# A change to a kernel

A Trainium2 kernel in raw Bass. Each change is traced through the code before it is run; then its result is given, and at the end why.

## The inputs

From the reference program:

~~~python
D_MODEL = 2048
BATCH = 1
SEQ = 256
DEPTH = 1
CHUNK = 64
N_META = 16
HEAD_DIM = 128
SB_HEADS = 8
FOX_HEADS = 8
SB_WIDTH = SB_HEADS * HEAD_DIM
FOX_WIDTH = FOX_HEADS * HEAD_DIM
MIX_WIDTH = SB_WIDTH + FOX_WIDTH
C_IN = 3 * SB_WIDTH + 4 * FOX_WIDTH + FOX_HEADS
Q_BLOCK = 128
PEER_HEADS = 8
PEER_TOPK = 16
N_KEYS = 128
N_EXPERTS = N_KEYS * N_KEYS
D_KEY = 256
PEER_BLOCK = 128
EPS = 1e-6
N_ATTN_HEADS = 8
ATTN_WIDTH = N_ATTN_HEADS * HEAD_DIM
MOBA_BLOCK = 256
MOBA_TOPK = 3
Q_CHUNK = 32
ROPE_THETA = 10000.0
SSM_WIDTH = D_MODEL // 2
SSM_GROUP = 16
SSM_GROUPS = SSM_WIDTH // SSM_GROUP
SSM_STATE = 64
FFN_HIDDEN = 5632
CONV_WIDTH = 3
N_BRANCHES = 2
N_MOD = 6
IN_WIDTH = 3 * ATTN_WIDTH + SSM_WIDTH + N_BRANCHES * D_MODEL
NEG_INF = -1e30
_drawn_inputs = setup_inputs
def setup_inputs(seed=0):
    out = dict(first_inputs(seed))
    for name, value in second_inputs(seed + 1).items():
        if name != "x":
            out[name + "_2"] = value
    return out
def setup_inputs(seed=0):
    import zlib
    import numpy as np
    out = dict(_drawn_inputs(seed))
    spreads = {}
    factors = {'fox_q_gain': 4.75,
     'fox_k_gain': 5.353,
     'sb_out_gain': 2.991,
     'fox_out_gain': 4.491,
     'norm_ffn': 2.714,
     'b_mod_2': 7.94,
     'norm1_g_2': 8.0,
     'q_norm_g_2': 8.0,
     'k_norm_g_2': 8.0,
     'ssm_lambda_re_2': 64.0,
     'ssm_lambda_im_2': 64.0,
     'ssm_log_dt_2': 64.0,
     'ssm_b_re_2': 64.0,
     'ssm_b_im_2': 64.0,
     'ssm_c_re_2': 64.0,
     'ssm_c_im_2': 64.0,
     'w_glu_2': 3.336,
     'b_glu_2': 196.793,
     'norm2_g_2': 8.0,
     'conv_b_2': 33.473}
    for name, (base, spread) in spreads.items():
        noise = np.random.default_rng([zlib.crc32(name.encode()), seed]).standard_normal(out[name].shape)
        drawn = base * np.exp(spread * noise) if base else spread * noise
        out[name] = __import__('jax').numpy.asarray(drawn.astype(out[name].dtype))
    for name, factor in factors.items():
        out[name] = (out[name] * factor).astype(out[name].dtype)
    return out
~~~

## The kernel

This version passes the check below. Parts that the changes do not touch are left out, as marked.

~~~python
from contextlib import ExitStack, contextmanager
import numpy as np
import concourse.bass as bass
from concourse import mybir
F32 = mybir.dt.float32
F32R = mybir.dt.float32r
I32 = mybir.dt.int32
U32 = mybir.dt.uint32
ALU = mybir.AluOpType
ACT = mybir.ActivationFunctionType
AX = mybir.AxisListType
P = 128
SEQ = 256
META = 16
KEYS = META + SEQ
D = 2048
KC = D // P
HEADS = 8
RING = 4
HALF = 1024
PAIRS = 2
SCALE = float(P) ** -0.5
EPS = 1e-6
TOPK = 16
GATED = 68
BESIDE = 128 - GATED
N_SUB = 128
SLOTS = HEADS * TOPK
FFN = 5632
FC = FFN // P
N_MOD = 6
MOD_FIRST = 3
MOD_RING = 4
QK_ROUNDS = (0, 8, 2, 10, 4, 12, 6, 14)
SCAN, HEADS_AT = 5, 45
FOX_AT, SB_AT = 21, 26
MOD_EARLY = 2
EARLY = 2
NEG = -1e30
LOWEST = -3.0e38
ROUND = 12582912.0
INV_2PI = 0.15915494309189535
TWO_PI_PARTS = (6.28125, 2029 / 2.0**20, 2 * np.pi - 6.28125 - 2029 / 2.0**20)
PI_BELOW = 3.1415925
STREAM = [("w_in", 112), ("w_out", 32), ("w_query", 32), ("peer_u", 256), ("peer_v", 256), ("w_in_2", 128),
          ("w_glu", 8), ("w_attn_br", 16), ("w_ssm_br", 16), ("w_out_2", 32), ("w_up", 176), ("w_down", 88)]
FIRST = {}
_n = 0
for _name, _halves in STREAM:
    FIRST[_name] = _n
    _n += _halves
TOTAL = _n
SPLITS = {"h": 4, "merged": 8, "h2": 12, "h3": 16, "ys0": 17, "ya": 18, "ys": 20, "m2": 24, "h4": 28}
class Steps:
    def __init__(self, eng, sem):
        self.eng, self.sem, self.done, self.turn = eng, sem, 0, 0
    def link(self, ins):
        ins.then_inc(self.sem, 1)
        self.done += 1
        self.eng.wait_ge(self.sem, self.turn + self.done)
    @contextmanager
    def loop(self, turns, links, first=0):
        with self.eng.Fori(first, turns) as i:
            self.done -= first * links
            before, self.turn = self.done, i * links
            yield i
# ... lines 67 to 72 stand in the diff
    ctx = ExitStack()
    with ctx:
        def sb(name, shape, dt=F32):
            return ctx.enter_context(nc.sbuf_tensor(name, shape, dt))
        def sem(name):
            return ctx.enter_context(nc.semaphore(name))
        at = -(-nc.sbuf_base // 32) * 32
        arena = sb("arena", [P, 2 * KC * KEYS])
        hhi = nc.alloc_sbuf_tensor_at("hhi", [P, KC, KEYS], F32R, offset=at)
        hlo = nc.alloc_sbuf_tensor_at("hlo", [P, KC, KEYS], F32R, offset=at + KC * KEYS * 4)
        raw = sb("raw", [P, RING, HALF])
        whi = sb("whi", [P, PAIRS, HALF], F32R)
        wlo = sb("wlo", [P, PAIRS, HALF], F32R)
        at_big = -(-nc.sbuf_base // 32) * 32
        big = sb("big", [P, 128 * SEQ])
        ident = sb("ident", [P, P])
        ones = sb("ones", [P, P])
        scrap = sb("scrap", [P, SEQ])
        later = scrap[:, 0:P]
        wf = scrap[:, P:].rearrange("p (a b) -> p a b", a=KC)
        swap = sb("swap", [P, P])
        ramp = sb("ramp", [P, SEQ])
        onecol = sb("onecol", [P, 63])
        causal = sb("causal", [P, 2, KEYS])
        vecs = sb("vecs", [P, 240])
        mod = sb("mod", [P, N_MOD * KC])
        gmod = sb("gmod", [P, KC])
        rstd = sb("rstd", [P, 2, KEYS])
        small = sb("small", [P, 44])
        late = sb("late", [P, 768])
        picked = late[:, :].rearrange("p (a b) -> p a b", a=3)
        convw = late[:, 0:352].rearrange("p (a b) -> p a b", a=4)
        posi = late[:, 352:608].bitcast(I32)
        lamp = late[:, 608:768].rearrange("p (a b) -> p a b", a=5)
        small_t = sb("small_t", [P, 10, 16])
        up_base = small_t[:, 0, 0:4 * EARLY]
        small2 = sb("small2", [P, 2, 32])
        idx = sb("idx", [P, 3, 16], U32)
        PS = ctx.enter_context(nc.psum_tensor("PS", [P, 8, 512], F32))
        def region(start, *shape):
            n = 1
            for s in shape:
                n *= s
            assert start + n <= 128 * SEQ
            v = big[:, start:start + n]
            if len(shape) == 1:
                return v
            names = "abcd"[:len(shape)]
            return v.rearrange(f"p ({' '.join(names)}) -> p {' '.join(names)}",
                               **{k: s for k, s in zip(names, shape)})
# ... lines 123 to 161 left out
        rows_one = rstd[:, :, :].rearrange("p a b -> p (a b)")[:, 0:512].rearrange("p (t i) -> p t i", t=4)
# ... lines 163 to 167 left out
        lam_t = [rstd[:, 0, 32 * k:32 * k + 32] for k in range(4)]
        lam_sin, lam_sinh = rstd[:, 1, 0:32], rstd[:, 1, 32:64]
# ... lines 170 to 194 left out
        early = nc.alloc_sbuf_tensor_at("early", [P, 2, KC, KEYS], F32R, offset=at_big + 4 * 24 * SEQ)
        cva = region(B2, SEQ)
        cgt = region(B2 + 256, SEQ)
# ... lines 198 to 201 left out
        quarters_used = sem("quarters_used")
# ... lines 203 to 205 left out
        banks_free = sem("banks_free")
# ... lines 207 to 218 left out
        rstd_ready = sem("rstd_ready")
# ... lines 220 to 263 left out
        up_pre, up_silu, act_ready = (sem("up_" + n) for n in "pre silu ready".split())
        acc_copied_a, acc_copied_v, acc_turned = sem("acc_copied_a"), sem("acc_copied_v"), sem("acc_turned")
        early_hi, early_lo, h_gained, h_plain, up_scaled, up_shifted = (
            sem(n) for n in "early_hi early_lo h_gained h_plain up_scaled up_shifted".split())
# ... lines 268 to 286 left out
        def _(pool):
# ... lines 288 to 354 left out
            pool.wait_ge(rstd_ready, 4)
            for k in range(4):
                part = h2b[:, 4 * k:4 * k + 4, :]
                pool.wait_ge(h_gained, 4 * k + 4)
                pool.tensor_tensor(part, part, rstd[:, 0, 0:SEQ].unsqueeze(1).to_broadcast([P, 4, SEQ]), ALU.mult).then_inc(h_plain, 1)
        @block.tensor
        def _(pe):
# ... lines 362 to 391 left out
            def dense_turn(name, chunk0, width, g, after=None, inputs=None, halves=None):
                h0_ = FIRST[name]
                o = KEYS - width
                if True:
                    for c in range(4):
                        pe.wait_ge(banks_free, g * 4 + (chunk0 + c + 1))
                        for half in range(2):
                            for kc in range(8):
# ... lines 400 to 407 left out
                                if kc % 4 == 3:
                                    last.then_inc(quarters_used, 1)
                        if after is not None:
                            after(c)
            def dense_step(name, chunk0, c, inputs=None, width=SEQ):
# ... lines 413 to 415 left out
                for half in range(2):
                    for kc in range(8):
# ... lines 418 to 425 left out
                        if kc % 4 == 3:
                            last.then_inc(quarters_used, 1)
            def dense_half(name, chunk0, base, hi=hhi[:, :, META:], lo=hlo[:, :, META:], shift=0):
                h0_ = FIRST[name]
                with pe.Fori(0, dict(STREAM)[name] // 8) as g:
                    for c in range(8):
                        pe.wait_ge(banks_free, g * 8 + (chunk0 + c + 1))
                        for kc in range(8):
# ... lines 434 to 438 left out
                            if kc % 4 == 3:
                                last.then_inc(quarters_used, 1)
            def spread(name, turns, first, staged):
                h0_ = FIRST[name]
                def body(g, opening):
                    for b in range(4):
                        pe.wait_ge(stage_lo, g * 4 + (staged + b + 1))
                        for half in range(2):
                            if opening and b == 0 and half == 1:
                                pe.wait_ge(banks_free, 4 + 336 + 2 * FC)
                            for m in range(8):
# ... lines 450 to 456 left out
                                if m % 4 == 3:
                                    last.then_inc(quarters_used, 1)
# ... lines 459 to 462 left out
            def spread_tokens(name, turns, staged):
                h0_ = FIRST[name]
                def body(g, opening):
                    for b in range(4):
                        opens = opening and b == 0
                        pe.wait_ge(stage_lo, g * 4 + (staged + b + 1))
                        for half in range(2):
                            for q in range(2):
# ... lines 471 to 478 left out
                                last.then_inc(quarters_used, 1)
# ... lines 480 to 494 left out
            pe.matmul(PS[:, 6, 0:KEYS], ones[:, :], rstd[:, 1, :], start=True, stop=True).then_inc(sums, 1)
# ... lines 496 to 562 left out
            def beside_in(c):
# ... lines 564 to 577 left out
                if 18 <= c < 26:
                    h = c - 18
                    pe.wait_ge(qk_ready, 2 * h)
                    head_spread(8 + h, 6, rstd[:, 0, META:KEYS])
                    head_spread(h, 7, rstd[:, 0, 0:KEYS])
# ... lines 583 to 609 left out
            for n in range(KC):
                pe.wait_ge(banks_free, 56 + n + 1)
                for half in range(2):
                    hi, lo = (fox_hi, fox_lo) if half == 0 else (hhi[:, 0:8, META:], hlo[:, 0:8, META:])
                    for kc in range(8):
# ... lines 615 to 621 left out
                        if kc % 4 == 3:
                            last.then_inc(quarters_used, 1)
# ... lines 624 to 691 left out
            def spread_two(r):
# ... lines 693 to 696 left out
                for k in range(2):
                    n = QK_ROUNDS[r] + k
                    last = pe.matmul(PS[:, 7, k * SEQ:(k + 1) * SEQ], spread_of(n),
                                     rstd[:, 0, 0:SEQ], start=True, stop=True)
# ... lines 701 to 725 left out
                        for j in range(2):
                            last = pe.transpose(PS[:, 6 + b, j * SEQ + t * P:j * SEQ + (t + 1) * P],
                                                a2_p[g % 2][:, b, t, j * P:(j + 1) * P], ident[:, :])
                last.then_inc(ma_pt, 1)
            def values(g):
                pe.wait_ge(ma_ptc, g + 1)
                pe.wait_ge(ma_v, g + 1)
                for b in range(2):
                    for j in range(2):
                        last = pe.matmul(PS[:, 6, b * SEQ:(b + 1) * SEQ], a2_vn[g % 2][:, b, j * P:(j + 1) * P],
                                         a2_pt[g % 2][:, b, j, :], start=j == 0, stop=j == 1)
                last.then_inc(ma_out, 1)
            def beside_in_2(c):
                if c == 1:
                    pe.wait_ge(modw_used, N_MOD * KC + MOD_RING)
                if 1 <= c <= 6:
                    sum_mod(modlate.rearrange("p a b -> p (a b)"), 8 * (c - 1), 8 * c, 0, 7)
                n, k = divmod(c - SCAN, 5)
                if k == 4 and 0 <= n < 8:
                    read_out(n)
                if k == 3 and -1 <= n < 7:
                    project(n + 1)
                if c == 25:
                    pe.wait_ge(mod_added, 1)
                    pe.wait_ge(banks_free, 4 + 216 + 24)
                    head_sums([p2[:, 32 + n, :] for n in range(16)], SEQ, 7)
                if c >= 29 and c % 2 == 1 and c < 45:
                    spread_two((c - 29) // 2)
                for g in range(4):
                    b = HEADS_AT + 3 * g
                    if c == b - 2:
                        swap_two(2 * g)
                    if c == b:
                        swap_two(2 * g + 1)
                    if c == b + 1:
                        scores(g)
                    if c == b + 4:
                        turn_weights(g)
                    if c == b + 6:
                        values(g)
            for c in range(64):
                dense_step("w_in_2", 216, c, SPLITS["h2"] if c == 0 else None)
                beside_in_2(c)
            pe.wait_ge(in_ready, SPLITS["ys0"])
            dense_half("w_glu", 280, 0, ysh, ysl, 2)
            pe.wait_ge(in_ready, SPLITS["ya"])
            pe.wait_ge(banks_free, 4 + 288)
            dense_half("w_attn_br", 288, 8)
            pe.wait_ge(in_ready, SPLITS["ys"])
            dense_half("w_ssm_br", 304, 0)
            for g in range(4):
# ... lines 777 to 783 stand in the diff
                        pe.wait_ge(lo_ready, 2 * (RING + FIRST["w_up"] + 8 * g + 2 * c + half) + kc // 4 % 2 + 1)
                    if g == 0 and c == 0 and (kc == 0 or kc >= 12):
                        pe.wait_ge(early_lo, max(kc + 2, 13))
                    at_ = slice(kc % 8 * P, (kc % 8 + 1) * P)
                    last = three(PS[:, c, 0:SEQ + 2], whi[:, half, at_], wlo[:, half, at_], early[:, 0, kc, 0:SEQ + 2],
                                 early[:, 1, kc, 0:SEQ + 2], kc == 0, kc == KC - 1)
                    if kc % 4 == 3:
                        last.then_inc(quarters_used, 1)
            for g in range(EARLY):
                for c in range(4):
                    early_chunk(g, c)
                    if g == 0 and c == 0:
                        sum_squares(sqb, squares_end, added_end)
            dense_turn("w_up", 336, SEQ, EARLY, inputs=SPLITS["m2"])
            dense("w_up", 336, SEQ, (EARLY + 1, FC // 2))
            spread("w_down", FC // 4, True, N_SUB)
        @block.scalar
        def _(sc):
            s = Steps(sc, act_steps)
            f = sc.activation
            def split(g, first, n):
                for k in range(2):
                    m = first + n + k
                    sc.wait_ge(raw_in[m % RING], g * 32 + 16 * (m // RING + 1))
                    for q in range(2):
                        sc.wait_ge(quarters_used, g * 16 + (2 * m + q + 1))
                        f(whi[:, m % PAIRS, quarter(q)], raw[:, m % RING, quarter(q)], ACT.Copy).then_inc(hi_ready, 1)
            def copy_out(name, chunk0, tiles, at, dst, func, width):
                with sc.Fori(0, tiles // 4) as g:
                    for k in range(4):
                        split(g, FIRST[name] + 2 * at, 2 * k + 2)
                        sc.wait_ge(quarters_used, g * 16 + 2 * (PAIRS + FIRST[name] + 2 * (at + k + 1)))
                        f(dst(g * 4 + (at + k)), PS[:, k, 0:width], func).then_inc(banks_free, 1)
            def copy_squares(name, dst, squares_to, width, turns=(0, 4)):
                with sc.Fori(*turns) as g:
                    for k in range(4):
                        split(g, FIRST[name], 2 * k + 2)
                        sc.wait_ge(quarters_used, g * 16 + 2 * (PAIRS + FIRST[name] + 2 * (k + 1)))
                        f(dst(g * 4 + k), PS[:, k, 0:width], ACT.Copy)
                        f(squares_to(g * 4 + k), PS[:, k, 0:width], ACT.Square).then_inc(banks_free, 1)
            def head_root(turn, width):
                sc.wait_ge(head_var, turn + 1)
                f(rstd[:, 0, 0:width], rstd[:, 0, 0:width], ACT.Sqrt).then_inc(head_rstd, 1)
            def split_only(name, tiles):
                with sc.Fori(0, tiles // 4) as g:
                    for k in range(4):
                        split(g, FIRST[name], 2 * k + 2)
            def split_input(n, src, base, group, o, shift=None):
                for k in range(src.shape[1] // group):
                    sc.wait_ge(in_f32, n + k + 1)
                    if shift is not None:
                        for c in range(base + k * group, base + (k + 1) * group):
                            i = f(hhi[:, c, o:], src[:, c - base, :], ACT.Identity, bias=shift(c))
# ... lines 837 to 840 left out
            def spread_in(name, turns, of, staged, last, lead=0, of_lead=None, beside=None):
                def body(g, end, of, to=None):
                    for k in range(4):
                        if not (end and k == 3):
                            sc.wait_ge(quarters_used, g * 16 + 2 * (PAIRS + FIRST[name] + 2 * k))
# ... lines 846 to 864 left out
            def root(n):
                sc.wait_ge(var_ready, n)
                f(rstd[:, 0, :], rstd[:, 0, :], ACT.Sqrt).then_inc(rstd_ready, 1)
# ... lines 868 to 870 left out
            for m in range(2):
                sc.wait_ge(raw_in[m], 16)
                sc.wait_ge(quarters_used, 2 * m + 2)
# ... lines 874 to 878 left out
            def split_half(m):
                sc.wait_ge(raw_in[m % RING], 16 * (m // RING + 1))
                for q in range(2):
                    sc.wait_ge(quarters_used, 2 * m + q + 1)
                    f(whi[:, m % PAIRS, quarter(q)], raw[:, m % RING, quarter(q)], ACT.Copy).then_inc(hi_ready, 1)
            def beside_in(c):
                if c == 5:
                    sc.wait_ge(flog_in, 1)
                    s.link(f(logt, logf, ACT.Abs))
                    s.link(f(logt, logt, ACT.Exp, scale=-1.0))
                    f(logt, logt, ACT.Ln, bias=1.0).then_inc(flog_ln, 1)
# ... lines 890 to 894 left out
                for h in range(HEADS):
# ... lines 896 to 900 left out
                    if c == a + 2:
                        sc.wait_ge(fa_max, h + 1)
                        f(fox_P[:, 0:META + P], fox_P[:, 0:META + P], ACT.Exp, bias=small[:, 2:3], accum_out=small[:, 4:5])
                        f(fox_P[:, META + P:], fox_P[:, META + P:], ACT.Exp, bias=small[:, 3:4],
# ... lines 905 to 914 left out
                    if c == b + 1:
# ... lines 916 to 918 left out
                        s.link(f(sb_e, sb_e, ACT.Exp, scale=-1.0))
                        f(sb_e, sb_e, ACT.Ln, bias=1.0).then_inc(sb_soft, 1)
# ... lines 921 to 932 left out
                if c == 49:
                    sc.wait_ge(mvar, 1)
                    f(rstd[:, 0, 0:SEQ], rstd[:, 0, 0:SEQ], ACT.Sqrt).then_inc(mrstd, 1)
                if c == 53:
# ... lines 937 to 939 left out
                    f(rstd[:, 1, 0:SEQ], rstd[:, 1, 0:SEQ], ACT.Sqrt).then_inc(mrstd, 1)
            for c in range(56):
# ... lines 942 to 944 left out
                else:
# ... lines 946 to 948 left out
                    sc.wait_ge(quarters_used, 2 * (PAIRS + 2 * 55 + 1))
                    f(hhi[:, 0:8, META:], sb_y, ACT.Copy).then_inc(in_hi, 1)
                sc.wait_ge(quarters_used, 2 * (PAIRS + 2 * (c + 1)))
# ... lines 952 to 962 left out
                elif c % 3 == 0:
                    f(sb_q[:, h % 2, :], PS[:, c % 2, 0:SEQ], ACT.Copy, scale=SCALE).then_inc(banks_free, 1)
# ... lines 965 to 987 left out
            def gelus(g, start, k):
                split(g, FIRST["peer_u"] + 2 * start, 2 * k + 2)
                sc.wait_ge(quarters_used, g * 16 + 2 * (PAIRS + FIRST["peer_u"] + 2 * (start + k + 1)))
# ... lines 991 to 995 left out
            with sc.Fori(0, 16) as u:
# ... lines 997 to 1000 left out
                f(best, best, ACT.Exp, bias=small[:, 6:7], accum_out=small[:, 7:8]).then_inc(best_exp, 1)
# ... lines 1002 to 1004 left out
            for c in range(GATED, N_SUB):
# ... lines 1006 to 1008 left out
                for k in range(4):
                    i = f(rows_one[:, k, :], ramp[:, 0:P], ACT.Abs, scale=-1.0, bias=picked[:, 0, 4 * b + k:4 * b + k + 1])
                s.link(i)
                f(rows_one, rows_one, ACT.Relu, scale=-1.0, bias=1.0).then_inc(rows_hot, 1)
                split(0, FIRST["peer_u"], 2 * c + 2)
                sc.wait_ge(quarters_used, 2 * (PAIRS + FIRST["peer_u"] + 2 * (c + 1)))
# ... lines 1015 to 1019 left out
            sc.wait_ge(quarters_used, 2 * (PAIRS + FIRST["peer_v"]))
            for k in range(2):
                for t in range(4):
                    token = 4 * (BESIDE + k) + t
                    i = f(rows_end[:, k, t, :], ramp[:, 0:P], ACT.Abs, scale=-1.0, bias=picked[:, 0, token:token + 1])
                s.link(i)
                f(rows_end[:, k, :, :], rows_end[:, k, :, :], ACT.Relu, scale=-1.0, bias=1.0).then_inc(rows_hot, 1)
            sc.wait_ge(gates_used, 4 + SEQ // 4)
            def state_steps(g):
                if g == 4:
                    sc.wait_ge(x1_saved, 16)
                    sc.dma_start(convw, d["convw"]).then_inc(lam_in, 16)
# ... lines 1032 to 1036 left out
                elif g == 7:
# ... lines 1038 to 1040 left out
                    f(lam_sinh, lamp[:, 4, :], ACT.Sin, scale=0.5).then_inc(lam_c, 1)
            spread_in("peer_v", N_SUB // 4, lambda j: ga[:, j - 16, :], 0, False, 4, lambda j: ga[:, j + 112, :], state_steps)
            sc.wait_ge(modw_used, N_MOD * KC + MOD_RING)
            for q in range(4):
                sc.wait_ge(quarters_used, 2 * (PAIRS + FIRST["w_in_2"]) - 3 + q)
# ... lines 1046 to 1051 left out
            def turns(n):
                if n >= 2:
                    sc.wait_ge(s5_x, n - 1)
                for q in range(4):
                    i = f(s5_sin[n % 2][:, q, :], ramp[:, :], ACT.Copy, scale=lamp[:, 2, 4 * n + q:4 * n + q + 1])
                s.link(i)
                f(s5_cos[n % 2], s5_sin[n % 2], ACT.Copy, bias=ROUND).then_inc(s5_raw, 1)
            def sines(n, part):
                cos, sin = s5_cos[n % 2], s5_sin[n % 2]
                if part == 0:
                    sc.wait_ge(s5_angr, n + 1)
                    f(cos, sin, ACT.Sin, scale=PI_BELOW)
                    s.link(f(sin, sin, ACT.Sin, scale=-2 * PI_BELOW))
                else:
                    s.link(f(cos, cos, ACT.Square))
                    f(cos, cos, ACT.Copy, scale=-2.0, bias=1.0).then_inc(s5_sinr, 1)
            def beside_in_2(c):
                if c == 1:
# ... lines 1070 to 1072 left out
                    s.link(f(cosr, angr, ACT.Sin, scale=0.5))
# ... lines 1074 to 1086 left out
                for g in range(4):
                    b = HEADS_AT + 3 * g
                    if c == b + 3:
# ... lines 1090 to 1094 left out
                        for b in range(2):
                            for t in range(2):
                                k = 2 * b + t
                                i = f(a2_p[g % 2][:, b, t, :], a2_p[g % 2][:, b, t, :], ACT.Exp,
                                      bias=small_t[:, g % 2, 4 + k:5 + k], accum_out=small_t[:, g % 2, 8 + k:9 + k])
# ... lines 1100 to 1103 left out
            for c in range(64):
                beside_in_2(c)
                split(0, FIRST["w_in_2"], 2 * c + 2)
                sc.wait_ge(quarters_used, 2 * (PAIRS + FIRST["w_in_2"] + 2 * (c + 1)))
# ... lines 1108 to 1110 left out
                    sc.wait_ge(s5_y, 8)
                of = PS[:, c % 2, 0:SEQ]
                if c < 8 or c >= 24:
                    f(p2[:, 24 + c if c < 8 else c - 8 if c < 32 else c, :], of, ACT.Copy).then_inc(banks_free, 1)
                else:
                    f(p2[:, c - 8, :], of, ACT.Copy)
                    f(p2[:, 24 + c, :], of, ACT.Square).then_inc(banks_free, 1)
            split_input(SPLITS["ys0"], p2[:, 0:8, :], 8, 8, META)
            def open_gate(n):
                f(p2[:, 32 + n, :], p2[:, 32 + n, :], ACT.Sigmoid).then_inc(gates_open, 1)
            for k in range(8):
                if k % 2 == 0:
                    split(0, FIRST["w_glu"], k + 2)
                sc.wait_ge(quarters_used, 2 * (PAIRS + FIRST["w_glu"] + k + 1))
                f(glug[:, k, :], PS[:, (k + 2) % 4, 0:SEQ], ACT.Sigmoid,
                  bias=vecs[:, V_BGLU + k:V_BGLU + k + 1]).then_inc(banks_free, 1)
                if k >= 4:
                    open_gate(k - 4)
            for k in range(16):
                for n in (2 * k + 4, 2 * k + 5):
                    if n < 32:
                        open_gate(n)
                if k % 2 == 0:
                    split(0, FIRST["w_attn_br"], k + 2)
                if k in (4, 5):
                    part = slice(4 * (k - 4), 4 * (k - 4) + 4)
                    sc.wait_ge(in_f32, SPLITS["ya"] + k - 3)
                    f(hhi[:, part, META:], p2[:, 24 + 4 * (k - 4):28 + 4 * (k - 4), :], ACT.Copy).then_inc(in_hi, 1)
            def merged_high(q):
                sc.wait_ge(in_f32, SPLITS["ys"] + q + 1)
                to = hhi[:, 8 + 4 * q:12 + 4 * q, META:] if q < 2 else mhi[:, 4 * q - 8:4 * q - 4, :]
                f(to, h2b[:, 4 * q:4 * q + 4, :], ACT.Copy).then_inc(in_hi, 1)
            for k in range(8):
                if k in (2, 4, 6):
                    merged_high(k // 2 - 1)
                split(0, FIRST["w_ssm_br"], 2 * k + 2)
            merged_high(3)
            f(early[:, 0, :, SEQ:SEQ + 2], mod[:, 48:64].unsqueeze(2).to_broadcast([P, KC, 2]), ACT.Copy).then_inc(early_hi, 1)
            for c in range(KC):
                split(0, FIRST["w_out_2"], 2 * c + 2)
                sc.wait_ge(banks_free, 4 + 320 + c + 1)
                f(early[:, 0, c, 0:SEQ], x2[:, c, :], ACT.Copy, scale=gmod[:, c:c + 1]).then_inc(early_hi, 1)
                f(sqb[:, c, :], x2[:, c, :], ACT.Square).then_inc(squares_end, 1)
            def high_tiles(k):
                sc.wait_ge(h_plain, k + 1)
                for c in range(4 * k, 4 * k + 4):
                    i = f(hhi[:, c, META:], h2b[:, c, :], ACT.Identity, bias=mod[:, 48 + c:49 + c])
                i.then_inc(in_hi, 1)
            def up_turn(g, end=False, early=False):
                for k in range(4):
                    if end and k == 3:
# ... lines 1162 to 1180 stand in the diff
            for g in range(EARLY):
                up_turn(g, early=True)
            with sc.Fori(EARLY, 21) as g:
                up_turn(g)
            up_turn(21, True)
            sc.wait_ge(act_ready, FC + 1)
            spread_in("w_down", FC // 4, lambda j: act[:, j, :], N_SUB, True)
        @block.vector
        def _(dv):
            s = Steps(dv, dve_steps)
            link = s.link
            def move(to, of):
                return dv.tensor_scalar(to, of, 1.0, None, ALU.mult)
            def hold():
                dv.memset(small[:, 30:31], 0.0)
            def split(g, first, n):
                for k in range(2):
                    m = first + n + k
                    for q in range(2):
                        dv.wait_ge(hi_ready, g * 16 + (2 * m + q + 1))
                        dv.tensor_tensor(wlo[:, m % PAIRS, quarter(q)], raw[:, m % RING, quarter(q)],
                                         whi[:, m % PAIRS, quarter(q)], ALU.subtract).then_inc(lo_ready, 1)
            def split_one(m):
                for q in range(2):
                    dv.wait_ge(hi_ready, 2 * m + q + 1)
                    dv.tensor_tensor(wlo[:, m % PAIRS, quarter(q)], raw[:, m % RING, quarter(q)],
                                     whi[:, m % PAIRS, quarter(q)], ALU.subtract).then_inc(lo_ready, 1)
            def split_input(n, src, base, group, o):
                for k in range(src.shape[1] // group):
                    dv.wait_ge(in_hi, n + k + 1)
                    where = slice(base + k * group, base + (k + 1) * group)
                    dv.tensor_tensor(hlo[:, where, o:], src[:, k * group:(k + 1) * group, :], hhi[:, where, o:],
                                     ALU.subtract).then_inc(in_ready, 1)
            def spread_in(name, turns, of, staged, last, lead=0, of_lead=None, beside=None):
                def body(g, end, of, to=None, beside=None):
                    for k in range(4):
                        if not (end and k == 3):
                            dv.wait_ge(stage_hi, g * 4 + (staged + k + 2))
                            dv.tensor_tensor(hlo[:, (k + 1) % 2, META:],
                                             to if to is not None and k == 3 else of(g * 4 + (k + 1)), hhi[:, (k + 1) % 2, META:],
                                             ALU.subtract).then_inc(stage_lo, 1)
                        if not (end and last and k == 3):
                            split(g, FIRST[name], 2 * k + 2)
                        if beside is not None:
                            beside(g, k)
                if lead:
                    dv.wait_ge(stage_hi, staged + 1)
                    dv.tensor_tensor(hlo[:, 0, META:], of_lead(0), hhi[:, 0, META:], ALU.subtract).then_inc(stage_lo, 1)
                    with dv.Fori(0, lead - 1) as g:
                        body(g, False, of_lead)
                    body(lead - 1, False, of_lead, of(4 * lead))
# ... lines 1232 to 1238 left out
            def normalise(turn, width, x, h, group0, gain, shift=None, bank=7):
                o = KEYS - width
                dv.wait_ge(sums, turn)
                link(dv.tensor_scalar(rstd[:, 1, 0:width], PS[:, bank, 0:width], 1.0 / D, EPS, ALU.mult, ALU.add))
                dv.reciprocal(rstd[:, 0, 0:width], rstd[:, 1, 0:width]).then_inc(var_ready, 1)
# ... lines 1244 to 1250 left out
                dv.wait_ge(rstd_ready, turn)
# ... lines 1252 to 1260 left out
                for k in range(4):
                    for c in range(4 * k, 4 * k + 4):
                        i = dv.scalar_tensor_tensor(h[:, c, :], x[:, c, :], gain(c), rstd[:, 0, 0:width], ALU.mult, ALU.mult)
# ... lines 1264 to 1269 left out
            def head_variance(turn, width, bank=4):
                dv.wait_ge(head_sum, turn + 1)
                link(dv.tensor_scalar(rstd[:, 1, 0:width], PS[:, bank, 0:width], 1.0 / P, EPS, ALU.mult, ALU.add))
                dv.reciprocal(rstd[:, 0, 0:width], rstd[:, 1, 0:width]).then_inc(head_var, 1)
# ... lines 1274 to 1284 left out
            link(dv.memset(rstd[:, :, :], 1.0))
            dv.memset(small[:, 26:27], 0.0).then_inc(lo_ready, 2 * RING)
            dv.memset(gmod[:, 15:16], 0.0).then_inc(quarters_used, 2 * PAIRS)
            dv.memset(small[:, 27:28], 0.0).then_inc(banks_free, 4)
            dv.memset(small[:, 28:29], 0.0).then_inc(modw_used, MOD_RING)
            for n, one in enumerate((s5_gel, ma_free, ma_free, rot_done, act_ready)):
# ... lines 1291 to 1298 left out
            dv.tensor_scalar(rstd[:, 1, :], PS[:, 7, 0:KEYS], 1.0 / 32, None, ALU.mult).then_inc(sums_kept, 1)
# ... lines 1300 to 1309 left out
            def split_half(m):
                for q in range(2):
                    dv.wait_ge(hi_ready, 2 * m + q + 1)
                    dv.tensor_tensor(wlo[:, m % PAIRS, quarter(q)], raw[:, m % RING, quarter(q)],
                                     whi[:, m % PAIRS, quarter(q)], ALU.subtract).then_inc(lo_ready, 1)
            def one_variance(part, of):
                link(dv.tensor_scalar(rstd[:, part, 0:SEQ], of, 1.0 / 1024, EPS, ALU.mult, ALU.add))
                dv.reciprocal(rstd[:, part, 0:SEQ], rstd[:, part, 0:SEQ]).then_inc(mvar, 1)
# ... lines 1318 to 1344 left out
            def beside_in(c):
# ... lines 1346 to 1390 left out
                if c in (50, 51):
                    dv.wait_ge(mrstd, 1)
                    for n in range(4 * (c - 50), 4 * (c - 50) + 4):
                        i = dv.scalar_tensor_tensor(fox_y[:, n, :], fox_y[:, n, :], vec(V_FOXG + n), rstd[:, 0, 0:SEQ], ALU.mult, ALU.mult)
# ... lines 1395 to 1401 left out
                if c in (54, 55):
# ... lines 1403 to 1406 left out
                    for n in range(4 * (c - 54), 4 * (c - 54) + 4):
                        i = dv.scalar_tensor_tensor(sb_y[:, n, :], sb_y[:, n, :], vec(V_SBG + n), rstd[:, 1, 0:SEQ], ALU.mult, ALU.mult)
# ... lines 1409 to 1427 left out
            with dv.Fori(0, 4) as g:
                for k in range(4):
                    split(g, FIRST["w_out"], 2 * k + 2)
                    dv.wait_ge(quarters_used, g * 16 + 2 * (PAIRS + FIRST["w_out"] + 2 * (k + 1)))
# ... lines 1432 to 1529 left out
            dv.wait_ge(quarters_used, 2 * (PAIRS + FIRST["peer_v"]))
# ... lines 1531 to 1589 left out
            for q in range(4):
                dv.wait_ge(quarters_used, 2 * (PAIRS + FIRST["w_in_2"]) - 3 + q)
# ... lines 1592 to 1743 left out
            for k in range(16):
# ... lines 1745 to 1755 left out
                dv.wait_ge(quarters_used, 2 * (PAIRS + FIRST["w_attn_br"] + k + 1))
# ... lines 1757 to 1761 left out
                          for t, m in ((hhi, mhi), (hlo, mlo)))
                dv.wait_ge(in_hi, SPLITS["ys"] + q + 1)
                dv.tensor_tensor(lo, h2b[:, 4 * q:4 * q + 4, :], hi, ALU.subtract).then_inc(in_ready, 1)
            for k in range(16):
                if k % 2 == 0:
                    split(0, FIRST["w_ssm_br"], k + 2)
                if k in (6, 10, 14):
                    merged_low((k - 6) // 4)
                dv.wait_ge(quarters_used, 2 * (PAIRS + FIRST["w_ssm_br"] + k + 1))
                dv.wait_ge(gates_open, 16 + k + 1)
                dv.tensor_tensor(mtmp[:, k % 2, :], PS[:, k % 4, 0:SEQ], p2[:, 48 + k, :], ALU.mult).then_inc(banks_free, 1)
                dv.wait_ge(banks_free, 4 + 304 + k + 1)
                i = dv.tensor_tensor(h2b[:, k, :], h2b[:, k, :], mtmp[:, k % 2, :], ALU.add)
                if k % 4 == 3:
                    i.then_inc(in_f32, 1)
                    dv.wait_ge(in_f32, SPLITS["ys"] + k // 4 + 1)
                else:
                    link(i)
            merged_low(3)
            link(dv.scalar_tensor_tensor(gmod[:, :], mod[:, 64:80], 1.0, vecs[:, V_N2:V_N2 + KC], ALU.add, ALU.mult))
            dv.wait_ge(early_hi, 1)
            dv.tensor_tensor(early[:, 1, :, SEQ:SEQ + 2], mod[:, 48:64].unsqueeze(2).to_broadcast([P, KC, 2]),
                             early[:, 0, :, SEQ:SEQ + 2], ALU.subtract).then_inc(early_lo, 1)
            def early_low(c):
                dv.wait_ge(early_hi, c + 2)
                dv.scalar_tensor_tensor(early[:, 1, c, 0:SEQ], x2[:, c, :], gmod[:, c:c + 1], early[:, 0, c, 0:SEQ],
                                        ALU.mult, ALU.subtract).then_inc(early_lo, 1)
            for c in range(KC):
                split_one(FIRST["w_out_2"] + 2 * c + 2)
                if c > 0:
                    early_low(c - 1)
                split_one(FIRST["w_out_2"] + 2 * c + 3)
                dv.wait_ge(quarters_used, 2 * (PAIRS + FIRST["w_out_2"] + 2 * (c + 1)))
                dv.scalar_tensor_tensor(x2[:, c, :], PS[:, c % 4, 0:SEQ], mod[:, 32 + c:33 + c], x2[:, c, :],
                                        ALU.mult, ALU.add).then_inc(banks_free, 1)
            dv.wait_ge(banks_free, 4 + 336)
            early_low(KC - 1)
            def up_variance():
                dv.wait_ge(sums, 4)
                link(dv.tensor_scalar(rstd[:, 1, 0:SEQ], PS[:, 7, 0:SEQ], 1.0 / D, EPS, ALU.mult, ALU.add))
                dv.reciprocal(rstd[:, 0, 0:SEQ], rstd[:, 1, 0:SEQ]).then_inc(var_ready, 1)
            def low_tiles(k):
                dv.wait_ge(in_hi, SPLITS["m2"] + k + 1)
                for c in range(4 * k, 4 * k + 4):
                    i = dv.scalar_tensor_tensor(hlo[:, c, META:], h2b[:, c, :], mod[:, 48 + c:49 + c], hhi[:, c, META:],
                                                ALU.add, ALU.subtract)
                i.then_inc(in_ready, 1)
            def up_turn(g, end=False, early=False):
                for k in range(4):
                    if end and k == 3:
# ... lines 1812 to 1833 stand in the diff
                        dv.tensor_tensor(act[:, g * 2 + k // 2, :], cva, cgt, ALU.mult).then_inc(act_ready, 1)
            for g in range(EARLY):
                up_turn(g, early=True)
            with s.loop(21, 4, EARLY) as g:
                up_turn(g)
            up_turn(21, True)
            spread_in("w_down", FC // 4, lambda j: act[:, j, :], N_SUB, True)
            for q in range(4):
                dv.wait_ge(quarters_used, 2 * (PAIRS + TOTAL) - 3 + q)
                for c in range(4 * q, 4 * q + 4):
                    i = dv.scalar_tensor_tensor(x2[:, c, :], PS[:, (c // 2 + 4) % 8, (c % 2) * SEQ:(c % 2 + 1) * SEQ],
                                                mod[:, 80 + c:81 + c], x2[:, c, :], ALU.mult, ALU.add)
                i.then_inc(y_ready, 1)
INPUTS = ("x", "vecs", "convw", "w_f", "keys", "pos", "lam", "s5_b", "s5_c", "w_mod") + tuple(n for n, _ in STREAM)
def kernel(x, meta_tokens, norm_mix, w_in, b_forget, fox_q_gain, fox_k_gain, sb_out_gain, fox_out_gain, w_out,
           norm_ffn, peer_w_query, peer_sub_keys, peer_u, peer_v, c_2, positions_2, w_mod_2, b_mod_2, norm1_g_2,
           w_in_2, q_norm_g_2, k_norm_g_2, ssm_lambda_re_2, ssm_lambda_im_2, ssm_log_dt_2, ssm_b_re_2, ssm_b_im_2,
           ssm_c_re_2, ssm_c_im_2, ssm_d_2, w_glu_2, b_glu_2, w_attn_br_2, w_ssm_br_2, w_out_2, norm2_g_2, w_up_2,
           conv_w_2, conv_b_2, w_down_2):
    import concourse.bacc as bacc
    from concourse.bass_utils import run_bass_kernel_spmd
    def columns(v):
        return np.asarray(v).reshape(-1, P).T
    def chunks(w):
        w = np.asarray(w).reshape(w.shape[0] // HALF, 8, P, w.shape[-1] // P, P)
        return w.transpose(3, 0, 2, 1, 4).reshape(-1, P, HALF)
    def rows_of(w):
        return w.reshape(-1, P, 2, HALF).transpose(0, 2, 1, 3).reshape(-1, P, HALF)
    a = {}
    rows = np.concatenate([np.asarray(meta_tokens), np.asarray(x)[0]], axis=0)
    a["x"] = rows.reshape(KEYS, KC, P).transpose(2, 1, 0)
    half = P // 2
    freq = (np.float32(10000.0) ** (-np.arange(half, dtype=np.float32) / np.float32(half))).astype(np.float32)
    bf = np.zeros((P, 1), np.float32)
    bf[:HEADS, 0] = np.asarray(b_forget)[0]
    vecs = [columns(v) for v in (norm_mix, sb_out_gain, fox_out_gain, fox_q_gain, fox_k_gain, norm_ffn, norm1_g_2,
                                 q_norm_g_2, k_norm_g_2, ssm_d_2, b_glu_2, norm2_g_2, b_mod_2, c_2)]
    vecs += [np.concatenate([freq, freq])[:, None], bf, np.zeros((P, 26), np.float32)]
    a["vecs"] = np.concatenate(vecs, axis=1)
    taps = np.concatenate([np.asarray(conv_w_2)[0], np.asarray(conv_b_2)], axis=0)
    a["convw"] = taps.reshape(4, 2, FC, P).transpose(3, 0, 2, 1).reshape(P, 4, 2 * FC)
    w_all = np.asarray(w_in)[0]
    order = list(range(24, 48)) + [8 * r + h for h in range(8) for r in range(3)] + list(range(48, 56))
    a["w_in"] = chunks(w_all[:, :56 * P].reshape(D, 56, P)[:, order].reshape(D, 56 * P))
    a["w_f"] = w_all[:, 56 * P:].reshape(KC, P, HEADS).transpose(1, 0, 2)
    a["w_out"] = chunks(np.roll(np.asarray(w_out)[0], HALF, axis=0))
    a["w_query"] = chunks(np.asarray(peer_w_query)[0])
    a["keys"] = np.asarray(peer_sub_keys)[0].reshape(16 * N_SUB, P).T
    a["peer_u"] = np.asarray(peer_u)[0]
    a["peer_u"] = a["peer_u"].reshape(N_SUB, N_SUB, 2, 8, P).transpose(1, 2, 4, 3, 0).reshape(-1, P, HALF)
# ... lines 1884 to 1893 left out
    a["w_up"] = up.transpose(1, 0, 2, 3, 4).reshape(-1, P, HALF)
# ... lines 1895 to 1920 left out
~~~

## The check

Each version is built for the chip and then run in the instruction-level simulator with its race detector on. The run must end, and the outputs must be finite and agree with the reference within bounds. A version can fail by a data race, a semaphore race, a deadlock, NaN or inf, wrong values, a read of memory that it has not written, or a refusal by the build. The simulator fills memory that was never written with NaN and refuses most reads of bytes that still belong to an earlier tile.

## Change 1, to the kernel above

~~~diff
--- before.py
+++ after.py
@@ -67,6 +67,8 @@
             assert self.done - before == links, (self.done - before, links)
             self.turn = 0
             self.done = before + links * turns
+def early_of(early, g, k):
+    return (() if k == 0 else (0, 1) if k == 1 else (k,)) if early and g == 0 else (k,)
 def quarter(q):
     return slice(q * HALF // 2, (q + 1) * HALF // 2)
 def build(nc, d, out):
@@ -777,7 +779,7 @@
                 dense_turn("w_out_2", 320, SEQ, g, None, SPLITS["ys"] if g == 0 else None,
                            ((hhi[:, 8:, META:], hlo[:, 8:, META:]), (mhi, mlo)))
             def early_chunk(g, c):
-                pe.wait_ge(banks_free, 4 + 336 + 4 * g + c)
+                pe.wait_ge(banks_free, 336 + 4 * g + c + 1)
                 for kc in range(KC):
                     half = kc // 8
                     if kc % 4 == 0:
@@ -1162,19 +1164,21 @@
                         sc.wait_ge(quarters_used, 2 * (PAIRS + FIRST["w_down"] - 2) + 1)
                         f(hhi[:, 0, META:], act[:, 0, :], ACT.Copy).then_inc(stage_hi, 1)
                     split(g, FIRST["w_up"], 2 * k + 2)
-                    if early and g == 0 and k == 0:
+                    if early and g == 0 and k == 1:
                         root(4)
                     if early and 3 <= 4 * g + k < 7:
                         high_tiles(4 * g + k - 3)
-                    if early:
-                        sc.wait_ge(up_scaled, g * 4 + k + 1)
-                        f(PS[:, k, 0:SEQ], PS[:, k, 0:SEQ], ACT.Identity, bias=up_base[:, 4 * g + k:4 * g + k + 1]).then_inc(up_shifted, 1)
-                        sc.wait_ge(up_shifted, g * 4 + k + 1)
-                    else:
-                        sc.wait_ge(quarters_used, g * 16 + 2 * (PAIRS + FIRST["w_up"] + 2 * (k + 1)))
-                    sc.wait_ge(act_ready, g * 2 + k // 2 + 1)
-                    f(cva if k % 2 == 0 else cgt, PS[:, k, 0:SEQ], ACT.Identity,
-                      scale=convw[:, 2, bass.ds(g * 4 + k, 1)], bias=convw[:, 3, bass.ds(g * 4 + k, 1)]).then_inc(up_pre, 1)
+                    for n in early_of(early, g, k):
+                        if early:
+                            sc.wait_ge(up_scaled, g * 4 + n + 1)
+                            f(PS[:, n, 0:SEQ], PS[:, n, 0:SEQ], ACT.Identity,
+                              bias=up_base[:, 4 * g + n:4 * g + n + 1]).then_inc(up_shifted, 1)
+                            sc.wait_ge(up_shifted, g * 4 + n + 1)
+                        else:
+                            sc.wait_ge(quarters_used, g * 16 + 2 * (PAIRS + FIRST["w_up"] + 2 * (n + 1)))
+                        sc.wait_ge(act_ready, g * 2 + n // 2 + 1)
+                        f(cva if n % 2 == 0 else cgt, PS[:, n, 0:SEQ], ACT.Identity,
+                          scale=convw[:, 2, bass.ds(g * 4 + n, 1)], bias=convw[:, 3, bass.ds(g * 4 + n, 1)]).then_inc(up_pre, 1)
                     if k % 2 == 1:
                         sc.wait_ge(banks_free, g * 4 + (4 + 336 + k + 1))
                         f(cgt, cgt, ACT.Silu).then_inc(up_silu, 1)
@@ -1812,22 +1816,23 @@
                         dv.wait_ge(stage_hi, N_SUB + 1)
                         dv.tensor_tensor(hlo[:, 0, META:], act[:, 0, :], hhi[:, 0, META:], ALU.subtract).then_inc(stage_lo, 1)
                     split(g, FIRST["w_up"], 2 * k + 2)
-                    dst = cva if k % 2 == 0 else cgt
-                    if early:
-                        c = 4 * g + k
-                        if c == 0:
-                            up_variance()
-                            dv.wait_ge(rstd_ready, 4)
-                        if c >= 4:
-                            low_tiles(c - 4)
-                        dv.wait_ge(quarters_used, 2 * (PAIRS + FIRST["w_up"] + 2 * (c + 1)))
-                        dv.tensor_copy(up_base[:, c:c + 1], PS[:, k, SEQ:SEQ + 1])
-                        dv.tensor_tensor(PS[:, k, 0:SEQ], PS[:, k, 0:SEQ], rstd[:, 0, 0:SEQ], ALU.mult).then_inc(up_scaled, 1)
-                    dv.wait_ge(up_pre, g * 4 + (k + 1))
-                    link(dv.scalar_tensor_tensor(dst[:, 1:], PS[:, k, 0:SEQ - 1], convw[:, 1, bass.ds(g * 4 + k, 1)],
-                                                 dst[:, 1:], ALU.mult, ALU.add))
-                    dv.scalar_tensor_tensor(dst[:, 2:], PS[:, k, 0:SEQ - 2], convw[:, 0, bass.ds(g * 4 + k, 1)],
-                                            dst[:, 2:], ALU.mult, ALU.add).then_inc(banks_free, 1)
+                    if early and g == 0 and k == 1:
+                        up_variance()
+                        dv.wait_ge(rstd_ready, 4)
+                    if early and g == 1:
+                        low_tiles(k)
+                    for n in early_of(early, g, k):
+                        if early:
+                            c = 4 * g + n
+                            dv.wait_ge(quarters_used, 2 * (PAIRS + FIRST["w_up"] + 2 * (c + 1)))
+                            dv.tensor_copy(up_base[:, c:c + 1], PS[:, n, SEQ:SEQ + 1])
+                            dv.tensor_tensor(PS[:, n, 0:SEQ], PS[:, n, 0:SEQ], rstd[:, 0, 0:SEQ], ALU.mult).then_inc(up_scaled, 1)
+                        dst = cva if n % 2 == 0 else cgt
+                        dv.wait_ge(up_pre, g * 4 + (n + 1))
+                        link(dv.scalar_tensor_tensor(dst[:, 1:], PS[:, n, 0:SEQ - 1], convw[:, 1, bass.ds(g * 4 + n, 1)],
+                                                     dst[:, 1:], ALU.mult, ALU.add))
+                        dv.scalar_tensor_tensor(dst[:, 2:], PS[:, n, 0:SEQ - 2], convw[:, 0, bass.ds(g * 4 + n, 1)],
+                                                dst[:, 2:], ALU.mult, ALU.add).then_inc(banks_free, 1)
                     if k % 2 == 1:
                         dv.wait_ge(banks_free, g * 4 + (4 + 336 + k + 1))
                         dv.wait_ge(up_silu, g * 2 + (k // 2 + 1))
~~~

### Trace

1. The diff, hunk by hunk.
   - New `early_of(early, g, k)`: returns `()`, `(0, 1)`, `(k,)` for k = 0, 1, 2 and above when `early and g == 0`, else `(k,)`.
   - `early_chunk` (tensor queue): the `banks_free` wait goes from `4 + 336 + 4g + c` to `336 + 4g + c + 1`. PSUM banks 0-3.
   - Scalar `up_turn`: `root(4)` moves from k = 0 to k = 1. The shift and first-tap work loops over `early_of`. It touches `up_scaled`, `up_shifted`, `act_ready`, `up_pre`, `cva`, `cgt`.
   - Vector `up_turn`: `up_variance()` and the `rstd_ready` wait move to k = 1, `low_tiles(k)` is keyed on g == 1, and the bank work loops over `early_of`. It touches `up_base`, `banks_free`, `rstd`.

2. The bank wait. `banks_free` is primed with 4, so chunk n is freed when the count reaches 4 + n + 1. Chunk n uses bank n % 4, and its previous tenant is n-4, freed at n + 1. The new wait for n = 336 + 4g + c is exactly n + 1.
   - (0,0): 337, chunk 332 freed, bank 0.
   - (0,3): 340, chunk 335 freed, bank 3.
   - (1,0): 341, chunk 336 freed.
   - (1,3): 344, chunk 339 freed.

   This matches `dense_turn`'s `g * 4 + (chunk0 + c + 1)`. The next turn, g = 2, c = 0, waits for 345, chunk 340. Bank reuse is covered.

3. What else did the old 340 at (0,0) guarantee? It meant all of `w_out_2` had been evicted. Could chunk 336 now read `early` too soon? At kc = 0 it waits `early_lo` >= 13. The count is 1 for the two extra columns, plus one per `early_low`, so 13 covers tiles 0 to 11. kc = 12 to 15 wait for 14, 15, 16, 17, and 17 is `early_low(15)`. Each `early_low(c)` first waits `early_hi` c + 2, so the high half is ordered as well. Later chunks follow on the same queue after the 17 was met. The explicit waits close this without the old one.

4. Could that wait inside chunk 336 cycle?
   - The vector queue at c = 15 splits halves +32 and +33 (the first two of `w_up`), waits `quarters_used` for chunk 335, evicts, waits 340 on its own increments, then waits `early_hi` 17.
   - The scalar queue waits `banks_free` 340, then writes tile 15.
   - Neither needs chunk 336.
   - Chunk 335 precedes chunk 336 on the tensor queue and its bank wait needs only chunk 331 freed.

   No cycle there.

5. Does postponing the bank 0 work to k = 1 block the stream? Scalar split of half m waits `2m + q + 1`, and with prime 4 that is half m-2 used. Halves are counted from the start of `w_up`.
   - k = 0: halves 2, 3 need chunk 336, which needs 337.
   - k = 1: halves 4, 5 need chunk 337, which needs `banks_free` 338, that is chunk 333. Chunk 336 need not be freed. Under the old wait this would have demanded 341 and hung, but that wait is gone.
   - k = 2: halves 6, 7 need chunk 338, bank wait 339.
   - k = 3: halves 8, 9 need chunk 339, bank wait 340, all of `w_out_2`.
   - g = 1, k = 0: halves 10, 11 need chunk 340, wait 341; chunk 336 was freed by the vector queue at g = 0, k = 1.
   - g = 1, k = 3: halves 16, 17 need chunk 343, wait 344; chunk 339 was freed at g = 0, k = 3.

   Every demand precedes its consumer.

6. The variance handshake at k = 1. Vector: split(4,5), `sums` 4, `var_ready`, then `rstd_ready` 4. Scalar: split(4,5), then `root(4)` waiting `var_ready` 4. `sums` comes from `sum_squares` after chunk (0,0), before chunk (0,1) on the tensor queue. Its producers are `sqb` writes already issued by the scalar queue before `up_turn`; the addition behind `added_end` is in left-out lines, and no printed wait ties it to the moved code. Pool's `rstd_ready` 4 is met later in program position but nothing before it on either queue needs `h_plain`: `high_tiles(0)` is at g = 0, k = 3. The handshake completes.

7. The pair (0, 1) traced.
   - Vector n = 0: quarters for chunk 336, copy `up_base[:, 0]`, scale bank 0, `up_scaled` 1.
   - Scalar n = 0: `up_scaled` 1, shift, `up_shifted` 1, `act_ready` 1 (primed), write `cva`, `up_pre` 1.
   - Vector: waits `up_pre` 1, linked tap, second tap, `banks_free` 341.
   - n = 1 repeats with `up_scaled` 2, `up_shifted` 2, `act_ready` 1, `cgt`, `up_pre` 2, `banks_free` 342.
   - Silu waits `4 + 336 + 2` = 342, and the product waits 342 and `up_silu` 1, then raises `act_ready` to 2.
   - k = 2 uses n = 2: `act_ready` 2, `cva` again after the product read it.

   Counts stay one per chunk and in order.

8. Is there a PSUM bank collision now that the tensor queue runs ahead? The Trainium skill's PSUM page makes any two engines on one bank and quadrant an error. While the vector and scalar queues touch bank 0 for chunk 336, tensor writes may go to banks 1, 2, 3, and bank 7 for the sums. Bank 0 is written again only at 341, raised by the last vector access, which itself follows `up_pre`, the last scalar access. During the eviction of bank 3 (chunk 335), chunks 336 to 338 use banks 0 to 2. Banks stay disjoint.

9. Vector reads after its own writes. The in-place scale of bank n is followed by the taps only after `up_pre`, which depends on `up_scaled`. The second tap follows a linked first. The second tap of n = 0 is unlinked, and the next instructions touch `up_base[:, 1]` and bank 1; the product reads `cva` only after 342. `rstd[:, 0]` is read after `rstd_ready` 4. `up_base` is read on the scalar queue behind an increment on a later vector instruction; the skill states that VectorE's queue is strict FIFO, and the pair of instructions is unchanged.

10. Semaphore races. In this phase `banks_free` is raised only by the vector queue, and `quarters_used` only by the tensor queue, so 337 to 340 each name one increment.

11. Loop turns 2 to 20: `early` is False, so `early and g == 0` never compares a loop register, and `early_of` gives `(k,)`. Each turn has four `link` calls, as `s.loop(21, 4, EARLY)` asserts. `up_turn(21, True)` is the same. The early turns have 1 + 4 and 4 links, as before.

12. The `hhi` refill: `high_tiles` still runs at 4g + k = 3 to 6 and `low_tiles(0..3)` at g = 1. `h_plain` depends on `rstd_ready` 4, hence on `sums` after chunk 336, so `w_out_2` has finished reading `hhi`. Chunks 337 to 343 read `early`, a separate buffer in `big`.

13. Weighing. No fault was found. The riskiest new access is the matmul of chunk 340 into bank 0 while the taps of the early turn are in progress, closed by `pe.wait_ge(banks_free, 336 + 4 * g + c + 1)` at 341. The next riskiest is chunk 336 reading `early` before all tiles exist, closed by `pe.wait_ge(early_lo, max(kc + 2, 13))`. The residual doubt is the left-out lines for `added_end` and `h_gained`. The change is expected to pass.

Verdict before the run: it passes the check (chance of passing: 92 in 100).

### Result

The version passed the check. It also gave the right result on a Trainium2 chip.

## Why change 1 passed

A near version deadlocked:

~~~text
DeadlockException: Deadlock detected!
simulate(): machine quiescent with 13 timeline(s) still parked — deadlock:
  Core 0: DVE waits for ACT, ACT waits for PE, PE waits for DVE.
  The program has branches, so an instruction said to be still to come may never run.
  Core 0: DVE is stuck at I-25180 (TensorTensor, kernel.py:1205): hi_ready (Sem104) is 1784 and must be >= 1785. ACT I-18915 (Activation, kernel.py:812) would add 1, but ACT is stuck at it; 87 more instructions would add to it.
  Core 0: ACT is stuck at I-18915 (Activation, kernel.py:812): quarters_used (Sem106) is 1784 and must be >= 1785. PE I-12768 (Matmult, kernel.py:367) would add 1, but comes 12 instructions after I
~~~

From that version to this one:

~~~diff
--- before.py
+++ after.py
@@ -780,5 +780,5 @@
                            ((hhi[:, 8:, META:], hlo[:, 8:, META:]), (mhi, mlo)))
             def early_chunk(g, c):
-                pe.wait_ge(banks_free, 4 + 336 + 4 * g + c)
+                pe.wait_ge(banks_free, 336 + 4 * g + c + 1)
                 for kc in range(KC):
                     half = kc // 8
~~~

Moving chunk 336's eviction to k = 1 puts it behind `split(g, FIRST["w_up"], 2 * k + 2)`, so the vector queue must see halves 892 and 893 split before it frees bank 0 (`w_up` begins at half 888). The scalar split of 892 waits for `quarters_used` 1785, the first quarter of half 890, which belongs to chunk 337. Chunk 337 must therefore start while chunk 336 is still unevicted.

`pe.wait_ge(banks_free, 336 + 4 * g + c + 1)` allows that: at g = 0, c = 1 it asks for 338, and 340 is reached once `w_out_2` is evicted. Bank reuse stays safe, since chunk 340 asks for 341, raised by chunk 336's last tap.

The near version differs only in this wait, which there asks for 341 at chunk 337. Its message fits. `quarters_used` 1784 is the priming 4 plus 2 × 890 halves, so chunk 336 is done and chunk 337 is not. `hi_ready` 1784 of 1785 is the vector queue at half 892. The message says PE waits for DVE; its text breaks off before naming the semaphore, but the only line that differs is the `banks_free` wait, which asks for 341 there while the count stands at 340. The deciding rule comes from the code: a wait may not need an increment placed behind work that itself needs the waiter.

The trace in hindsight. The forecast was right. Step 5 decided it: chunk 337 needs 338, while the old wait "would have demanded 341 and hung", as the near version's run shows. Recounted, its other demands hold too.

Step 8 is false where it says that during the eviction of bank 3 "chunks 336 to 338 use banks 0 to 2". Chunk 336 waits at kc = 15 for `early_lo` 17, and `early_low(KC - 1)` comes after `banks_free` 340, so only chunk 336, up to kc = 14 at most, can overlap that eviction. Step 8 is also too wide where it lets the tensor queue write banks 1, 2, 3 and 7 while bank 0 is evicted. The split of halves 892 and 893 needs chunk 337 finished, `up_variance` has waited for the sums in bank 7, and chunk 339 needs halves 894 and 895, which the vector queue splits only at k = 2. Only chunk 338, in bank 2, can overlap. Its conclusion of disjoint banks stands.

Step 6 left `added_end` and step 13 left `h_gained` open, on left-out lines; the simulator pass settles both for the checker only. Step 9's `up_base` ordering rests on queue order, which the change does not alter.

To carry over. When an eviction is moved behind a later weight split in a ring shared by several engines, compute which chunk that split needs consumed, and check that the chunk's bank wait does not count the moved eviction. A bank wait should name the previous tenant of that bank and no later eviction that is placed behind work that itself needs the waiter.
